# Ordering of the Pool engine's mask construction in the attention and pooling setup

A Trainium2 kernel in raw Bass, reviewed for correctness before it was run.

## The reference

~~~python
import math
import jax, jax.numpy as jnp
from jax import lax
import numpy as np
D_MODEL = 1024
BATCH = 1
SEQ = 256
DEPTH = 2
CHUNK = 64
WINDOW = 128
WIN_CHUNKS = WINDOW // CHUNK
WIN_KEYS = WIN_CHUNKS * CHUNK
ATTN_WIDTH = D_MODEL // 2
POOL_WIDTH = D_MODEL - ATTN_WIDTH
HEAD_DIM = 64
N_Q_HEADS = ATTN_WIDTH // HEAD_DIM
N_KV_HEADS = 2
Q_PER_KV = N_Q_HEADS // N_KV_HEADS
KV_WIDTH = N_KV_HEADS * HEAD_DIM
POOL_WINDOWS = (2, 4, 8, 16)
N_POOL_GROUPS = len(POOL_WINDOWS)
POOL_GROUP_WIDTH = POOL_WIDTH // N_POOL_GROUPS
IN_WIDTH = ATTN_WIDTH + 2 * KV_WIDTH + POOL_WIDTH
D_FF = 2816
N_EXPERTS = 8
TOP_K = 2
N_DENSE = (DEPTH + 1) // 2
N_MOE = DEPTH // 2
RMS_EPS = 1e-6
kernel_name = "hybrid_swa_sink_pool_moe_sandwich"
def rms_norm(x, g):
    xf = x.astype(jnp.float32)
    y = xf * lax.rsqrt(jnp.mean(xf * xf, axis=-1, keepdims=True) + RMS_EPS)
    return (y * g.astype(jnp.float32)).astype(x.dtype)
def alibi_slopes(n_heads):
    h = jnp.arange(1, n_heads + 1, dtype=jnp.float32)
    return jnp.exp2(-8.0 * h / n_heads)
def window_attention(q, k, v, sinks):
    B, S = q.shape[0], q.shape[1]
    nc = S // CHUNK
    qb = q.reshape(B, nc, CHUNK, N_KV_HEADS, Q_PER_KV, HEAD_DIM)
    def windows(a):
        a = a.reshape(B, nc, CHUNK, N_KV_HEADS, HEAD_DIM)
        a = jnp.pad(a, ((0, 0), (WIN_CHUNKS - 1, 0), (0, 0), (0, 0), (0, 0)))
        return jnp.concatenate([a[:, j:j + nc] for j in range(WIN_CHUNKS)], axis=2)
    kw, vw = windows(k), windows(v)
    scores = jnp.einsum('bnqkgd,bnskd->bnkgqs', qb, kw).astype(jnp.float32) * (HEAD_DIM ** -0.5)
    qi = jnp.arange(CHUNK)
    kj = jnp.arange(WIN_KEYS)
    dist = jnp.abs(qi[:, None] + (WIN_CHUNKS - 1) * CHUNK - kj[None, :]).astype(jnp.float32)
    slopes = alibi_slopes(N_Q_HEADS).reshape(N_KV_HEADS, Q_PER_KV)
    scores = scores - slopes[:, :, None, None] * dist
    key_pos = (jnp.arange(nc)[:, None] - (WIN_CHUNKS - 1)) * CHUNK + kj[None, :]
    valid = key_pos >= 0
    scores = jnp.where(valid[None, :, None, None, None, :], scores, -jnp.inf)
    sink = jnp.broadcast_to(sinks.astype(jnp.float32).reshape(N_KV_HEADS, Q_PER_KV, 1, 1),
                            scores.shape[:-1] + (1,))
    probs = jax.nn.softmax(jnp.concatenate([scores, sink], axis=-1), axis=-1)[..., :-1]
    o = jnp.einsum('bnkgqs,bnskd->bnqkgd', probs.astype(vw.dtype), vw)
    return o.reshape(B, S, N_Q_HEADS * HEAD_DIM)
def multiscale_pool(u, pool_w, pool_scale):
    B, S, _ = u.shape
    uf = u.astype(jnp.float32)
    cs0 = jnp.pad(jnp.cumsum(uf, axis=1), ((0, 0), (1, 0), (0, 0)))
    pos = jnp.arange(1, S + 1, dtype=jnp.float32)
    outs = []
    for g, w in enumerate(POOL_WINDOWS):
        sl = slice(g * POOL_GROUP_WIDTH, (g + 1) * POOL_GROUP_WIDTH)
        hi = cs0[:, 1:, sl]
        lo = jnp.pad(cs0[:, :S + 1 - w, sl], ((0, 0), (w - 1, 0), (0, 0)))
        count = jnp.minimum(pos, float(w))[None, :, None]
        outs.append((hi - lo) / count - uf[:, :, sl])
    pooled = jnp.stack(outs, axis=2).astype(u.dtype)
    y = jnp.einsum('bsgc,gcd->bsgd', pooled, pool_w).reshape(B, S, POOL_WIDTH)
    return y * pool_scale
def swiglu(t, w_gate, w_up, w_down):
    return (jax.nn.silu(t @ w_gate) * (t @ w_up)) @ w_down
def moe_swiglu(h, w_router, w_gate, w_up, w_down):
    B, S, Dm = h.shape
    t = h.reshape(B * S, Dm)
    logits = (t @ w_router).astype(jnp.float32)
    top_vals, top_idx = lax.top_k(logits, TOP_K)
    top_w = jax.nn.softmax(top_vals, axis=-1)
    gates = jnp.sum(jax.nn.one_hot(top_idx, N_EXPERTS, dtype=jnp.float32) * top_w[..., None], axis=1)
    out = jnp.zeros((B * S, Dm), dtype=jnp.float32)
    for e in range(N_EXPERTS):
        ye = swiglu(t, w_gate[e], w_up[e], w_down[e]).astype(jnp.float32)
        out = out + gates[:, e:e + 1] * ye
    return out.astype(h.dtype).reshape(B, S, Dm)
def setup_inputs(seed: int = 0) -> dict:
    key = jax.random.key(seed)
    ks = jax.random.split(key, 20)
    f = jnp.float32
    def nrm(k, shape, fan_in):
        return jax.random.normal(k, shape, f) * (fan_in ** -0.5)
    def gain(k, shape):
        return 1.0 + 0.1 * jax.random.normal(k, shape, f)
    return {
        "x": jax.random.normal(ks[0], (BATCH, SEQ, D_MODEL), f),
        "pre_mix_gain": gain(ks[1], (DEPTH, D_MODEL)),
        "w_in": nrm(ks[2], (DEPTH, D_MODEL, IN_WIDTH), D_MODEL),
        "attn_sinks": jax.random.normal(ks[3], (DEPTH, N_Q_HEADS), f),
        "pool_w": nrm(ks[4], (DEPTH, N_POOL_GROUPS, POOL_GROUP_WIDTH, POOL_GROUP_WIDTH), POOL_GROUP_WIDTH),
        "pool_scale": gain(ks[5], (DEPTH, POOL_WIDTH)),
        "attn_out_gain": gain(ks[6], (DEPTH, ATTN_WIDTH)),
        "pool_out_gain": gain(ks[7], (DEPTH, POOL_WIDTH)),
        "w_out": nrm(ks[8], (DEPTH, D_MODEL, D_MODEL), D_MODEL),
        "post_mix_gain": gain(ks[9], (DEPTH, D_MODEL)),
        "pre_ffn_gain": gain(ks[10], (DEPTH, D_MODEL)),
        "post_ffn_gain": gain(ks[11], (DEPTH, D_MODEL)),
        "dense_w_gate": nrm(ks[12], (N_DENSE, D_MODEL, D_FF), D_MODEL),
        "dense_w_up": nrm(ks[13], (N_DENSE, D_MODEL, D_FF), D_MODEL),
        "dense_w_down": nrm(ks[14], (N_DENSE, D_FF, D_MODEL), D_FF),
        "moe_router": nrm(ks[15], (N_MOE, D_MODEL, N_EXPERTS), D_MODEL),
        "moe_w_gate": nrm(ks[16], (N_MOE, N_EXPERTS, D_MODEL, D_FF), D_MODEL),
        "moe_w_up": nrm(ks[17], (N_MOE, N_EXPERTS, D_MODEL, D_FF), D_MODEL),
        "moe_w_down": nrm(ks[18], (N_MOE, N_EXPERTS, D_FF, D_MODEL), D_FF),
    }
def reference(x, pre_mix_gain, w_in, attn_sinks, pool_w, pool_scale, attn_out_gain, pool_out_gain,
              w_out, post_mix_gain, pre_ffn_gain, post_ffn_gain, dense_w_gate, dense_w_up,
              dense_w_down, moe_router, moe_w_gate, moe_w_up, moe_w_down):
    B, S, _ = x.shape
    for l in range(DEPTH):
        h = rms_norm(x, pre_mix_gain[l])
        proj = h @ w_in[l]
        q = proj[..., :ATTN_WIDTH].reshape(B, S, N_Q_HEADS, HEAD_DIM)
        k = proj[..., ATTN_WIDTH:ATTN_WIDTH + KV_WIDTH].reshape(B, S, N_KV_HEADS, HEAD_DIM)
        v = proj[..., ATTN_WIDTH + KV_WIDTH:ATTN_WIDTH + 2 * KV_WIDTH].reshape(B, S, N_KV_HEADS, HEAD_DIM)
        u = proj[..., ATTN_WIDTH + 2 * KV_WIDTH:]
        ya = window_attention(q, k, v, attn_sinks[l])
        yp = multiscale_pool(u, pool_w[l], pool_scale[l])
        y = jnp.concatenate([rms_norm(ya, attn_out_gain[l]), rms_norm(yp, pool_out_gain[l])], axis=-1)
        y = y @ w_out[l]
        x = x + rms_norm(y, post_mix_gain[l])
        h = rms_norm(x, pre_ffn_gain[l])
        if l % 2 == 0:
            i = l // 2
            f_out = swiglu(h, dense_w_gate[i], dense_w_up[i], dense_w_down[i])
        else:
            i = l // 2
            f_out = moe_swiglu(h, moe_router[i], moe_w_gate[i], moe_w_up[i], moe_w_down[i])
        x = x + rms_norm(f_out, post_ffn_gain[l])
    return x
_drawn_inputs = setup_inputs
def setup_inputs(seed=0):
    import zlib
    import numpy as np
    out = dict(_drawn_inputs(seed))
    spreads = {}
    factors = {}
    for name, (base, spread) in spreads.items():
        noise = np.random.default_rng([zlib.crc32(name.encode()), seed]).standard_normal(out[name].shape)
        drawn = base * np.exp(spread * noise) if base else spread * noise
        out[name] = __import__('jax').numpy.asarray(drawn.astype(out[name].dtype))
    for name, factor in factors.items():
        out[name] = (out[name] * factor).astype(out[name].dtype)
    return out
~~~

## The kernel before

This version failed with a data race:

~~~text
RaceCondition: Serialization hazard (Pool instruction with Q7 core 4 writing SBUF partitions 64-79 then Pool instruction with Q7 core 0 writing SBUF partitions 64-79): the earlier instruction is Pool instruction #19 and engine Pool is only synchronized with Pool instructions through #18 when the current instruction issues; two Q7 cores both reading, or both writing, the same 16 SBUF partitions at the same time can corrupt data and hang the Pool engine (seen on trn2 hardware). Make the Pool engine wait for the earlier instruction's completion before it issues the current one.
Earlier instruction:
I-1647 :  PL TensorScalarAffineSelect wait:S[masks_made]>=7 out=[dt.float32@u_rows_set+512:[[1024, 128], [1, 512]]] in=[R[Pool_zero], dt.float32@u_rows_set+512:[[1024, 128], [1, 512]]] base=1 pattern=[[0, 4], [1, 128]] channel_multiplier=-1 compare_op=AluOpType.is_gt fill_value=nan  update:S[masks_made]++1
Current instruction:
I-1650 :  PL Memset out=[dt.float32@u_rows_set+65664:[[1024, 64], [1, 64]]] mode=Const constant=1900671690  update:S[masks_made]++1
~~~

Parts that the change does not touch are left out, as marked.

~~~python
from contextlib import ExitStack
import concourse.bass as bass
from concourse import mybir
F32 = mybir.dt.float32
F32R = mybir.dt.float32r
I32 = mybir.dt.int32
ACT = mybir.ActivationFunctionType
ALU = mybir.AluOpType
AX = mybir.AxisListType
P = 128
EPS = 1e-6
CHUNK = 64
HEAD_DIM = 64
N_HEADS = 8
POOL_WINDOWS = (2, 4, 8, 16)
PAD = 16
FAR = 1e30
NOT_CHOSEN = -4096.0
PRE_MIX, POOL, ATTN, POST_MIX, PRE_FFN, POST_FFN = range(6)
T_MIX, T_OUT, T_FFN = range(3)
B_GU, B_TP, B_MISC, B_Y = 0, 2, 3, 4
B_HT, B_XG = 6, 7
B_XT = {T_MIX: (2, 4), T_OUT: (4, 6), T_FFN: (4, 6)}
B_KV, B_U, B_Q, B_KT, B_POOLED, B_POOL_OUT = (0, 2), (1, 0), (3, 7), 6, (1, 0), 1
B_SCORES0, B_SCORES1, B_ATTN, B_OUT = 4, (2, 6), (4, 2), (0, 2)
AW = HEAD_DIM + 1
def build_trunk(nc, x, pre_mix_gain, w_in, attn_sinks, pool_w, pool_scale, attn_out_gain, pool_out_gain, w_out,
                post_mix_gain, pre_ffn_gain, post_ffn_gain, dense_w_gate, dense_w_up, dense_w_down, moe_router,
                moe_w_gate, moe_w_up, moe_w_down, out):
    _, S, D = x.shape
    DEPTH = w_in.shape[0]
    E, _, F = moe_w_gate.shape[1:]
    KT = D // P
    TT = S // P
    FC = 256
    NCH = F // FC
    HALF = D // 2
    NG = len(POOL_WINDOWS)
    QM = HALF // P
    assert (S, D, TT, KT, DEPTH) == (256, 1024, 2, 8, 2) and NCH * FC == F and NCH % 2 == 1 and E % 2 == 0
    W_IN_USES, W_OUT_USES = 3, 2
    MIX_USES = W_IN_USES + W_OUT_USES
# ... lines 43 to 46 left out
    NORMS = []
# ... lines 48 to 55 left out
    PIECES = 2 * NCH
    WIDE = 2 * FC
    CHUNKS = (NCH + 1) // 2
    PIECE0 = 2 * use_ffn(1)
    HIDDEN0 = TT * NCH
    BANK_LEN = 512
# ... lines 62 to 83 left out
    tok_dram = nc.dram_tensor("tok_rows", [S, D], F32)
    y_dram = nc.dram_tensor("y_rows", [(E - 1) * P, D], F32)
    with ExitStack() as ctx:
        def sb(name, shape, dt=F32, at=ctx):
            return at.enter_context(nc.sbuf_tensor(name, shape, dt))
        def sem(name):
            return ctx.enter_context(nc.semaphore(name))
# ... lines 91 to 103 left out
        gains = [sb(f"gains{i}", [P, D]) for i in range(3)]
        pool_w_sb = sb("pool_w_sb", [P, NG, P])
        ident = sb("ident", [P, P])
        eps = sb("eps", [P, 1])
# ... lines 108 to 110 left out
        sinks = sb("sinks", [P, DEPTH, N_HEADS])
        recip_count = sb("recip_count", [P, NG, PAD])
        spare = sb("spare", [P, 4])
        overflow = sb("overflow", [1, 2], I32)
# ... lines 115 to 119 left out
        slopes = sb("slopes", [P, N_HEADS, P], F32R, at=mix)
        means0 = sb("means0", [P, NG, P], at=mix)
        means1 = sb("means1", [P, NG, P], at=mix)
        means_prev = sb("means_prev", [P, NG, PAD], at=mix)
        v_rows = sb("v_rows", [P, TT, 2, AW], at=mix)
        probs0 = sb("probs0", [P, N_HEADS, P], at=mix)
        u_rows = sb("u_rows", [P, TT, HALF], at=mix)
        pooled_t = sb("pooled_t", [P, TT, NG, P], at=mix)
        junk = sb("junk", [P, HALF], mybir.dt.bfloat16, at=mix)
        row_max = sb("row_max", [P, TT, N_HEADS], at=mix)
# ... lines 130 to 137 left out
        far = u_rows[:, 0, 0:P + 3 * CHUNK]
        band = u_rows[:, 1, :].rearrange("p (g s) -> p g s", g=NG)
        def scores_at(t, s):
            if t == 0:
# ... lines 142 to 201 left out
        ps = ctx.enter_context(nc.psum_tensor("ps", [P, 8, 512], F32))
# ... lines 203 to 217 left out
        const_made = sem("const_made")
        masks_made = sem("masks_made")
        attn_const_made = sem("attn_const_made")
        zeros_made = sem("zeros_made")
# ... lines 222 to 317 left out
        GAIN_BYTES = {ATTN: 32, POOL: 16}
# ... lines 319 to 322 left out
            return chunk * TT + t
        def ffn_steps(eng, step, tail):
            for c in (0, 1):
                step(c, use_ffn(0) + c, c)
            with eng.Fori(0, (NCH - 3) // 2) as m:
                for c in (2, 3):
                    step(c, m * 2 + (use_ffn(0) + c), m * 2 + c, m)
            step(NCH - 1, use_ffn(0) + NCH - 1, NCH - 1)
            tail(NCH - 1)
        def piece(parity, h, columns=None):
            if columns is None:
                return (slice(None), parity, slice(h * KT // 2, (h + 1) * KT // 2))
            return (slice(None), parity, slice(None), slice(columns, columns + FC))
        U_ORDER = [(0, 0), (1, 0), (0, 1), (1, 1)]
        M_KV, M_U0, M_Q0, M_Q1, M_U1A, M_U1B, M_OUT0A, M_OUT0B, M_OUT1A, M_OUT1B = range(2 * MIX_USES)
        def mix_piece(l, m):
            slot, h = use_mix(l, m // 2) % 2, m % 2
            if m < M_U1A:
                return slot, h, (slice(None), slot, slice(None), slice(h * FC, (h + 1) * FC))
            if m < M_OUT0A:
                return slot, h, (slice(None), slot, slice(h * KT // 2, (h + 1) * KT // 2), slice(0, FC))
            return slot, h, (slice(None), slot, slice(h * KT // 2, (h + 1) * KT // 2))
        def mix_count(l, m):
            return 2 * use_mix(l, 0) + m + 1
        block = ctx.enter_context(nc.Block())
        @block.sync
        def _(sp):
            def free_piece(use, h):
                if not (isinstance(use, int) and use < 2):
                    sp.wait_ge(gu_lo_done, use * 2 + (h - 3))
            W_IN_COLUMNS = {M_KV: HALF, M_U0: HALF + 2 * P, M_Q0: 0, M_Q1: FC, M_U1A: HALF + 4 * P, M_U1B: HALF + 4 * P}
            def load_mix(l, m):
                slot, h, _ = mix_piece(l, m)
                base = 2 * use_mix(l, 0)
                if m in (M_KV, M_U0):
                    free = base - 2
                elif m in (M_Q0, M_Q1):
                    free = base
                elif m in (M_U1A, M_U1B):
                    free = mix_count(l, M_KV)
                elif m in (M_OUT0A, M_OUT0B):
                    free = mix_count(l, M_Q1)
                else:
                    free = mix_count(l, M_U1B)
                if free > 0:
                    sp.wait_ge(gu_lo_done, free)
                k0, kn = (0, KT) if m < M_U1A else (h * KT // 2, KT // 2)
                if m < M_U1A:
                    to, c0, n = slice(h * FC, (h + 1) * FC), W_IN_COLUMNS[m], FC
                elif m < M_OUT0A:
                    to, c0, n = slice(0, FC), W_IN_COLUMNS[m], FC
                else:
                    to, c0, n = slice(0, WIDE), (m - M_OUT0A) // 2 * WIDE, WIDE
                w = w_in[l] if m < M_OUT0A else w_out[l]
                for k in (k0, k0 + kn // 2):
                    sp.dma_start(raw_gu[:, slot, k:k + kn // 2, to],
                                 w[k * P:(k + kn // 2) * P, c0:c0 + n].rearrange("(k p) n -> p k n", p=P)
                                 ).then_inc(gu_loaded[slot][h], 16)
            def load_gate_up(w_gate, w_up, use, parity, cols, after_mix=False):
                for h in range(2):
                    free_piece(use, 1 if after_mix else h)
                    k0 = h * KT // 2
                    for n, w in enumerate((w_gate, w_up)):
                        sp.dma_start(raw_gu[:, parity, k0:k0 + KT // 2, n * FC:(n + 1) * FC],
                                     w[k0 * P:(k0 + KT // 2) * P, cols].rearrange("(k p) n -> p k n", p=P)
                                     ).then_inc(gu_loaded[parity][h], 16)
            def free_down(chunk):
                if not (isinstance(chunk, int) and chunk < 2):
                    sp.wait_ge(d_lo_done, chunk * 2 - 2)
            def load_down(w_down, rows_of_chunk, d_parity):
                sp.dma_start(raw_d[:, d_parity, :, :], w_down[rows_of_chunk, :].rearrange("(k p) n -> p k n", p=P)
                             ).then_inc(d_loaded[d_parity], 16)
            def load_network(w_gate, w_up, w_down, use0, load_next):
                def gate_up(c, m=None):
                    c_at = c if m is None else m * 2 + c
                    load_gate_up(w_gate, w_up, use0 + c_at, (use0 + c) % 2, bass.ds(c_at * FC, FC), after_mix=c == 1)
                def down(c, m=None):
                    c_at = c if m is None else m * 2 + c
                    free_down(c_at)
                    load_down(w_down, bass.ds(c_at * FC, FC), c % 2)
                gate_up(1)
                for c in (0, 1):
                    down(c)
                    gate_up(c + 2)
                with sp.Fori(0, (NCH - 5) // 2) as m:
                    for c in (2, 3):
                        down(c, m)
                        gate_up(c + 2, m)
                down(NCH - 3)
                gate_up(NCH - 1)
                down(NCH - 2)
                load_next()
                down(NCH - 1)
            def expert_rows(w, e):
                return w[0, e].rearrange("k n -> k n") if isinstance(e, int) else \
                    w[0, bass.ds(e, 1)].rearrange("a k n -> (a k) n")
            def load_piece(i, q, e, j):
                n = piece_of(i, q, j) + PIECE0
                slot = piece_slot(q, j)
                if isinstance(n, int) and n < PIECE0 + 4:
                    sp.wait_ge(gu_lo_done, n - n % 2 - 2)
                else:
                    sp.wait_ge(gu_lo_done, n - 3)
                if j < PIECES - 2:
                    k0, kn, c0 = (j % 4) * 2, 2, (j // 4) * WIDE
                else:
                    k0, kn, c0 = (j - (PIECES - 2)) * KT // 2, KT // 2, F - FC
                cn = 4 * FC // kn
                to = flat_piece(raw_gu, slot).rearrange("p (k w c) -> p k w c", k=kn, w=2)
                for part, w in enumerate((moe_w_gate, moe_w_up)):
                    sp.dma_start(to[:, :, part, :], expert_rows(w, e)[k0 * P:(k0 + kn) * P, c0:c0 + cn]
                                 .rearrange("(k p) n -> p k n", p=P)).then_inc(gu_loaded[slot // 2][slot % 2], 16)
            def load_expert(i, q, e, after):
                for r in range(NCH):
                    free_down(down_of(i, q, r))
                    load_down(expert_rows(moe_w_down, e), slice(r * FC, (r + 1) * FC), down_slot(q, r))
                    for j in (2 * r + 7, 2 * r + 8):
                        if j < PIECES:
                            load_piece(i, q, e, j)
                        elif after is not None:
                            load_piece(i, q + 1, after, j - PIECES)
            for m in range(2 * MIX_USES):
                load_mix(0, m)
            u = use_ffn(0)
            load_gate_up(dense_w_gate[0], dense_w_up[0], u, u % 2, slice(0, FC), after_mix=True)
            def load_first_mix():
                load_mix(1, M_KV)
                load_mix(1, M_U0)
            load_network(dense_w_gate[0], dense_w_up[0], dense_w_down[0], u, load_first_mix)
            for m in range(M_Q0, 2 * MIX_USES):
                load_mix(1, m)
            for j in range(4):
                load_piece(0, 0, 0, j)
            for t in range(TT):
                sp.wait_ge(rows_ready, tr_id(1, T_FFN, t) + 1)
                sp.dma_start(tok_dram[t * P:(t + 1) * P, :], rows[:, t, :]).then_inc(tok_stored, 16)
            for j in range(4, 7):
                load_piece(0, 0, 0, j)
            for e in range(E):
                load_expert(0, e, e, e + 1 if e + 1 < E else None)
            sp.wait_ge(slots_ready, 1)
            count = sp.value_load(overflow[0:1, 0:1], min_val=0, max_val=S)
            with sp.If(count > P):
                sp.wait_ge(early_summed, TT)
                for t in range(TT):
                    sp.dma_start(rows[:, t, :], tok_dram[t * P:(t + 1) * P, :]).then_inc(rows_reloaded, 16)
                with sp.Fori(0, E // 2) as i:
                    for q in (E, E + 1):
                        e = i * 2 + (q - E)
                        for j in range(7):
                            load_piece(i, q, e, j)
                        load_expert(i, q, e, None)
            for t in range(TT):
                sp.wait_ge(x_updated, TT * (2 * DEPTH - 1) + t + 1)
                sp.dma_start(out[0, t * P:(t + 1) * P, :], x_res[:, t, :]).then_inc(out_stored, 16)
            sp.wait_ge(out_stored, 16 * TT)
        @block.gpsimd
        def _(pool):
            pool.memset(ident[:], 0.0).then_inc(const_made, 1)
            pool.memset(eps[:], EPS).then_inc(const_made, 1)
            pool.wait_ge(const_made, 2)
            pool.affine_select(out=ident[:], in_=ident[:], compare_op=ALU.not_equal, fill=1.0, base=0,
                               pattern=[[-1, P]], channel_multiplier=1).then_inc(const_made, 1)
            pool.iota(recip_count[:], pattern=[[0, NG], [1, PAD]], base=1, channel_multiplier=0,
                      allow_small_or_imprecise_dtypes=True).then_inc(const_made, 1)
            pool.dma_start(sinks[:].rearrange("p l h -> p (l h)"),
                           attn_sinks.rearrange("(a l) h -> a (l h)", a=1).broadcast_to([P, DEPTH * N_HEADS])
                           ).then_inc(sinks_loaded, 16)
            def load_gain(n):
                s, l, what = gain_plan[n]
                fill = gain_of(l, what)[1]
                if fill:
                    _, lf, former = [g for g in gain_plan[:n] if g[0] == s][-1]
                    pool.wait_ge(*{PRE_MIX: (rows_ready, tr_id(lf, T_MIX, 1) + 1),
                                   POOL: (pool_scaled, TT * (lf + 1)),
                                   ATTN: (rows_ready, tr_id(lf, T_OUT, 1) + 1),
                                   POST_MIX: (x_updated, TT * (2 * lf + 1)),
                                   PRE_FFN: (rows_ready, tr_id(lf, T_FFN, 1) + 1),
                                   POST_FFN: (x_updated, TT * (2 * lf + 2))}[former])
                wide = lambda g: g[l:l + 1, :].broadcast_to([P, g.shape[1]])
                if what == ATTN:
                    pool.dma_start(gains[s][:, 0:HALF], wide(attn_out_gain)).then_inc(gain_loaded[s], 16)
                    pool.dma_start(gains[s][:, HALF:D], wide(pool_out_gain)).then_inc(gain_loaded[s], 16)
                elif what == POOL:
                    pool.dma_start(gains[s][:, 0:HALF], wide(pool_scale)).then_inc(gain_loaded[s], 16)
                else:
                    g = {PRE_MIX: pre_mix_gain, POST_MIX: post_mix_gain, PRE_FFN: pre_ffn_gain,
                         POST_FFN: post_ffn_gain}[what]
                    pool.dma_start(gains[s][:], wide(g)).then_inc(gain_loaded[s], 16)
            def make_masks():
                pool.iota(far[:, 0:P], pattern=[[-1, P]], base=0, channel_multiplier=1,
                          allow_small_or_imprecise_dtypes=True).then_inc(masks_made, 1)
                pool.iota(far[:, P:P + 3 * CHUNK], pattern=[[-1, 3 * CHUNK]], base=CHUNK, channel_multiplier=1,
                          allow_small_or_imprecise_dtypes=True).then_inc(masks_made, 1)
                pool.memset(band[:], 1.0).then_inc(masks_made, 1)
                for g, w in enumerate(POOL_WINDOWS):
                    pool.memset(means_prev[:, g, :], 1.0 / w).then_inc(masks_made, 1)
                pool.wait_ge(masks_made, 3 + NG)
                pool.affine_select(out=band[:], in_=band[:], compare_op=ALU.is_gt, fill=0.0, base=1,
                                   pattern=[[0, NG], [1, P]], channel_multiplier=-1).then_inc(masks_made, 1)
                pool.memset(far[0:CHUNK, CHUNK:P], FAR).then_inc(masks_made, 1)
                pool.memset(far[0:CHUNK, P + 2 * CHUNK:P + 3 * CHUNK], FAR).then_inc(masks_made, 1)
                pool.memset(far[CHUNK:P, P:P + CHUNK], FAR).then_inc(masks_made, 1)
                pool.wait_ge(masks_made, 7 + NG)
                for g, w in enumerate(POOL_WINDOWS):
                    pool.affine_select(out=band[:, g, :], in_=band[:, g, :], compare_op=ALU.is_gt, fill=0.0, base=w,
                                       pattern=[[-1, P]], channel_multiplier=1).then_inc(masks_made, 1)
                    pool.affine_select(out=means_prev[:, g, :], in_=means_prev[:, g, :], compare_op=ALU.is_gt, fill=0.0,
                                       base=w - P, pattern=[[-1, PAD]], channel_multiplier=1).then_inc(masks_made, 1)
                pool.memset(v_rows[:, :, :, HEAD_DIM:AW], 1.0).then_inc(masks_made, 1)
            def make_zeros(l):
                if l:
                    pool.wait_ge(d_used, NCH)
                pool.memset(probs1[:, :, 0:CHUNK], 0.0).then_inc(zeros_made, 1)
            load_gain(0)
            make_masks()
            make_zeros(0)
            for n in (1, 2):
                load_gain(n)
            pool.dma_start(pool_w_sb[:], pool_w[0].rearrange("g c d -> c g d")).then_inc(pool_w_loaded, 16)
            for n in range(3, 6):
                load_gain(n)
            pool.wait_ge(pool_mm, TT)
            pool.dma_start(pool_w_sb[:], pool_w[1].rearrange("g c d -> c g d")).then_inc(pool_w_loaded, 16)
            for n in range(6, 9):
                load_gain(n)
            make_zeros(1)
            for n in range(9, 12):
                load_gain(n)
            pool.wait_ge(rows_ready, tr_id(1, T_OUT, 1) + 1)
            pool.dma_start(router_raw[:], moe_router[0].rearrange("(k p) e -> p k e", p=P)
                           ).then_inc(router_loaded, 16)
            pool.iota(slot_iota[:], pattern=[[1, P]], base=0, channel_multiplier=0,
                      allow_small_or_imprecise_dtypes=True).then_inc(ffn_const_made, 1)
            pool.memset(ones[:], 1.0).then_inc(ffn_const_made, 1)
            pool.memset(before[:], 1.0).then_inc(ffn_const_made, 1)
            pool.memset(tie[:], 1.0).then_inc(ffn_const_made, 1)
            pool.memset(slot[:], NOT_CHOSEN).then_inc(ffn_const_made, 1)
            pool.iota(tok_iota[:], pattern=[[P, TT], [0, 2]], base=0, channel_multiplier=1,
                      allow_small_or_imprecise_dtypes=True).then_inc(ffn_const_made, 1)
            pool.iota(dest0[:], pattern=[[0, TT], [P, E - 1]], base=1, channel_multiplier=0,
                      allow_small_or_imprecise_dtypes=True).then_inc(ffn_const_made, 1)
            pool.wait_ge(ffn_const_made, 7)
            pool.affine_select(out=before[:], in_=before[:], compare_op=ALU.is_gt, fill=0.0, base=0,
                               pattern=[[1, P]], channel_multiplier=-1).then_inc(ffn_const_made, 1)
            pool.affine_select(out=tie[:], in_=tie[:], compare_op=ALU.is_gt, fill=0.0, base=0,
                               pattern=[[1, E], [-1, E]], channel_multiplier=0).then_inc(ffn_const_made, 1)
            def gather(to, table, index):
                return pool.indirect_dma_start(to, None, table, bass.IndirectOffsetOnAxis(ap=index, axis=0))
            pool.wait_ge(tok_stored, 16 * TT)
            pool.wait_ge(tok_row_ready, 1)
            gather(picked[:], tok_dram[:, :], tok_row[:, 0:1]).then_inc(picked_loaded, 16)
            pool.wait_ge(tok_row_ready, 2)
            pool.wait_ge(picked_turned, 2)
            gather(picked[:], tok_dram[:, :], tok_row[:, 1:2]).then_inc(picked_loaded, 16)
            for e in range(E):
                if e + 2 < E:
                    pool.wait_ge(picked_turned, 2 * (e + 2))
                    gather(picked[:], tok_dram[:, :], tok_row[:, e + 2:e + 3]).then_inc(picked_loaded, 16)
                if e == E - 1:
                    break
                pool.wait_ge(y_copied, e + 1)
                pool.dma_start(y_dram[e * P:(e + 1) * P, :], y_sb[:]).then_inc(y_stored, 16)
            pool.wait_ge(back_ready, 1)
            pool.wait_ge(y_stored, 16 * (E - 1))
            for t in range(TT):
                gather(acc[:, t, :], y_dram[:, :], back_row[:, 1, t:t + 1]).then_inc(early_loaded, 16)
            for t in range(TT):
                gather(rows[:, t, :], y_dram[:, :], back_row[:, 0, t:t + 1]).then_inc(early_loaded, 16)
        @block.scalar
        def _(act):
            for t in range(TT):
                act.dma_start(x_res[:, t, :], x[0, t * P:(t + 1) * P, :]).then_inc(x_loaded[t], 16)
            def split_gu(c, use, parity, h, level, columns=None):
                act.wait_ge(gu_loaded[parity][h], level)
                act.wait_ge(gu_used, c - 1)
                at = piece(parity, h, columns)
                act.copy(hi_gu[at], raw_gu[at]).then_inc(gu_hi_done, 1)
            def split_mix(l, m):
                slot, h, at = mix_piece(l, m)
                act.wait_ge(gu_loaded[slot][h], 32 * (use_mix(l, m // 2) // 2 + 1))
                if m in (M_Q0, M_Q1) and l:
                    act.wait_ge(gu_used, NCH)
                elif m in (M_U1A, M_U1B):
                    act.wait_ge(kv_mm, TT * (l + 1))
                elif m in (M_OUT0A, M_OUT0B):
                    act.wait_ge(q_mm, 2 * (l + 1))
                elif m in (M_OUT1A, M_OUT1B):
                    act.wait_ge(u_mm, 2 * TT * (l + 1))
                act.copy(hi_gu[at], raw_gu[at]).then_inc(gu_hi_done, 1)
            def split_first(l, j):
                if l:
                    split_piece(0, 0, j)
                    return
                use = use_ffn(0) + j // 2
                act.wait_ge(gu_loaded[use % 2][j % 2], 32 * (use // 2 + 1))
                act.wait_ge(*((w_out_used, 1) if j < 2 else (out_mm, TT)))
                at = piece(use % 2, j % 2)
                act.copy(hi_gu[at], raw_gu[at]).then_inc(gu_hi_done, 1)
            def norm(idx, src, junk_out, n):
                act.activation(junk_out, src, ACT.Square, accum_out=sum_sq[:, idx:idx + 1]).then_inc(sq_done, 1)
                act.wait_ge(sq_done, idx + 1)
                act.activation(root[:, idx:idx + 1], sum_sq[:, idx:idx + 1], ACT.Sqrt, scale=1.0 / n,
                               bias=eps[:, 0:1]).then_inc(root_done, 1)
            def transposed(l, n, t):
                act.wait_ge(tr_done, tr_id(l, n, t) + 1)
                act.copy(xt_hi[:, :, t * P:(t + 1) * P],
                         banks(B_XT[n][t], 2).rearrange("p (k s) -> p k s", k=KT)).then_inc(xt_hi_done, 1)
            def copy_kv(l, t):
                act.wait_ge(kv_mm, TT * l + t + 1)
                act.copy(k_rows[:, t, :, :, :], ps[:, B_KV[t], 0:P].rearrange("p (g a d) -> p g a d", g=2, a=1)
                         .broadcast_to([P, 2, 2, HEAD_DIM])).then_inc(kv_copied, 1)
                act.copy(v_rows[:, t, :, 0:HEAD_DIM], ps[:, B_KV[t], P:2 * P].rearrange("p (g d) -> p g d", g=2)
                         ).then_inc(kv_copied, 1)
            def copy_q(l, n):
                act.wait_ge(q_mm, 2 * l + n + 1)
                act.copy(q_t[:, 2 * n:2 * n + 2, :], ps[:, B_Q[n], :].rearrange("p (m s) -> p m s", m=2)
                         ).then_inc(q_copied, 1)
            def copy_u(l, t):
                act.wait_ge(u_mm, 2 * TT * l + U_ORDER.index((1, t)) + 1)
                act.wait_ge(attn_const_made, 1)
                act.copy(u_rows[:, t, :], ps[:, B_U[t], :]).then_inc(u_copied, 1)
            def copy_pooled(l, t):
                act.wait_ge(pooled_mm, TT * l + t + 1)
                act.copy(pooled_t[:, t, :, :], ps[:, B_POOLED[t], :].rearrange("p (g s) -> p g s", g=NG)
                         ).then_inc(pooled_copied, 1)
            def softmax(l, t):
                nk = (P, 3 * CHUNK)[t]
                act.wait_ge(top_ready, TT * l + t + 1)
                for s in range(N_HEADS):
                    act.activation(probs[t][:, s, t * CHUNK:t * CHUNK + nk], scores_at(t, s), ACT.Exp,
                                   bias=neg_top[:, t, s:s + 1], scale=HEAD_DIM ** -0.5).then_inc(exp_done, 1)
                act.wait_ge(gap_ready, TT * l + t + 1)
                act.activation(sink_exp[:, t, :], sink_gap[:, t, :], ACT.Exp).then_inc(sink_exp_done, 1)
            def copy_probs(l, t):
                act.wait_ge(probs_turned, TT * l + t + 1)
                b0, n = ((B_SCORES0, 1), (B_SCORES1[0], 2))[t]
                act.copy(probs[t][:, 0:4, :], banks(b0, n).rearrange("p (h k) -> p h k", h=4)
                         ).then_inc(probs_copied_a, 1)
            def head_norms(l, t):
                for n in (ATTN, POOL):
                    if n == POOL:
                        act.wait_ge(pool_scaled, TT * l + t + 1)
                    else:
                        act.wait_ge(attn_scaled, TT * l + t + 1)
                    c0 = HALF if n == POOL else 0
                    norm(norm_id(l, n, t), rows[:, t, c0:c0 + HALF], junk[:], HALF)
            def pre_mix(l, t):
                if l:
                    act.wait_ge(x_updated, TT * (2 * l - 1) + t + 1)
                else:
                    act.wait_ge(x_loaded[t], 16)
                norm(norm_id(l, PRE_MIX, t), x_res[:, t, :], rows[:, t, :], D)
            def post_mix(l, t):
                act.wait_ge(out_mm, TT * l + t + 1)
                norm(norm_id(l, POST_MIX, t), banks(B_OUT[t], 2), rows[:, t, :], D)
            def pre_ffn(l, t):
                act.wait_ge(x_updated, TT * 2 * l + t + 1)
                norm(norm_id(l, PRE_FFN, t), x_res[:, t, :], rows[:, t, :], D)
            def post_ffn(t):
                act.wait_ge(*((ffn_tile0, 1) if t == 0 else (d_used, NCH)))
                norm(norm_id(0, POST_FFN, t), banks(B_Y + 2 * t, 2), rows[:, t, :], D)
            def mixing(l):
                if l == 0:
                    act.activation(spare[:, 1:2], eps[:, 0:1], ACT.Sqrt)
                    for t in range(TT):
                        pre_mix(l, t)
                    split_mix(l, M_KV)
                    transposed(l, T_MIX, 0)
                    split_mix(l, M_U0)
                    transposed(l, T_MIX, 1)
                    split_mix(l, M_Q0)
                    split_mix(l, M_Q1)
                else:
                    split_mix(l, M_Q0)
                    for t in range(TT):
                        post_ffn(t)
                    for t in range(TT):
                        pre_mix(l, t)
                    transposed(l, T_MIX, 0)
                    split_mix(l, M_Q1)
                    transposed(l, T_MIX, 1)
                copy_kv(l, 0)
                copy_kv(l, 1)
                split_mix(l, M_U1A)
                split_mix(l, M_U1B)
                copy_q(l, 0)
                act.wait_ge(k_turned, l + 1)
                act.copy(k_t[:], ps[:, B_KT, :].rearrange("p (g s) -> p g s", g=2)).then_inc(k_copied, 1)
                copy_q(l, 1)
                split_mix(l, M_OUT0A)
                copy_u(l, 0)
                split_mix(l, M_OUT0B)
                softmax(l, 0)
                copy_pooled(l, 0)
                copy_probs(l, 0)
                act.wait_ge(zeros_made, l + 1)
                softmax(l, 1)
                head_norms(l, 0)
                copy_u(l, 1)
                transposed(l, T_OUT, 0)
# ... lines 724 to 911 left out
        def _(pe):
# ... lines 913 to 979 left out
            def pool_means(l, t):
                pe.wait_ge(u_copied, TT * l + t + 1)
                for g in range(NG):
                    c = slice(g * P, (g + 1) * P)
                    o = ps[:, B_POOLED[t], c]
# ... lines 985 to 988 left out
            def pool_products(l, t):
                pe.wait_ge(pooled_copied, TT * l + t + 1)
                pe.wait_ge(pool_w_loaded, 16 * (l + 1))
                if t:
                    pe.wait_ge(pool_scaled, TT * l + 1)
                for g in range(NG):
                    last = pe.matmul(ps[:, B_POOL_OUT, g * P:(g + 1) * P], pooled_t[:, t, g, :], pool_w_sb[:, g, :],
                                     start=True, stop=True)
# ... lines 997 to 1014 left out
            def mixing(l):
# ... lines 1016 to 1029 left out
                pe.wait_ge(attn_const_made, 1)
                pe.wait_ge(masks_made, 4 + NG + 4 + 2 * NG)
                pe.wait_ge(k_copied, l + 1)
                pe.wait_ge(q_copied, 2 * (l + 1))
# ... lines 1034 to 1297 left out
        def _(dve):
# ... lines 1299 to 1341 left out
            def make_constants():
# ... lines 1343 to 1346 left out
                for s in range(N_HEADS):
                    h = (s % 4) * 2 + s // 4
                    slope = 2.0 ** (-8.0 * (h + 1) / N_HEADS)
                    dve.tensor_scalar(slopes[:, s, :], ident[:], -slope * HEAD_DIM ** 0.5, None, ALU.mult)
                dve.wait_ge(masks_made, 7 + NG + 2 * NG)
                dve.scalar_tensor_tensor(dist[:], far, -1.0, far, ALU.mult, ALU.max)
                for g, w in enumerate(POOL_WINDOWS):
                    link(dve.scalar_tensor_tensor(means1[:, g, :], band[:, g, :], 1.0 / w, ident[:], ALU.mult, ALU.subtract))
                link(dve.tensor_copy(means0[:], means1[:]))
                own = ident[:, 0:PAD].rearrange("p (a s) -> p a s", a=1).broadcast_to([P, NG, PAD])
                link(dve.tensor_tensor(means0[:, :, 0:PAD], band[:, :, 0:PAD], recip_count[:], ALU.mult))
                dve.tensor_tensor(means0[:, :, 0:PAD], means0[:, :, 0:PAD], own, ALU.subtract
# ... lines 1359 to 1693 left out
_INS = ["x", "pre_mix_gain", "w_in", "attn_sinks", "pool_w", "pool_scale", "attn_out_gain", "pool_out_gain", "w_out",
        "post_mix_gain", "pre_ffn_gain", "post_ffn_gain", "dense_w_gate", "dense_w_up", "dense_w_down",
        "moe_router", "moe_w_gate", "moe_w_up", "moe_w_down"]
def kernel(**inputs):
# ... lines 1698 to 1702 left out
    for name in _INS:
        a = np.ascontiguousarray(inputs[name])
        arrays[f"in_{name}"] = a
        args.append(nc.dram_tensor(f"in_{name}", a.shape, mybir.dt.from_np(a.dtype), kind="ExternalInput").ap())
    out = nc.dram_tensor("out_0", arrays["in_x"].shape, F32, kind="ExternalOutput").ap()
# ... lines 1708 to 1711 left out
~~~

## The change

`make_masks` builds the ALiBi distance table `far` and the pooling band `band` in the two halves of `u_rows`, with iotas, memsets and affine selects on the Pool engine. The change makes Pool wait for the first in-place select over `band` to complete before it fills the masked blocks of `far` with `FAR`. The half-height memsets then start only after the full-height select has left every Q7 core, which answers the reported serialization hazard.

~~~diff
--- before.py
+++ after.py
@@ -519,8 +519,9 @@
                     pool.memset(means_prev[:, g, :], 1.0 / w).then_inc(masks_made, 1)
                 pool.wait_ge(masks_made, 3 + NG)
                 pool.affine_select(out=band[:], in_=band[:], compare_op=ALU.is_gt, fill=0.0, base=1,
                                    pattern=[[0, NG], [1, P]], channel_multiplier=-1).then_inc(masks_made, 1)
+                pool.wait_ge(masks_made, 4 + NG)
                 pool.memset(far[0:CHUNK, CHUNK:P], FAR).then_inc(masks_made, 1)
                 pool.memset(far[0:CHUNK, P + 2 * CHUNK:P + 3 * CHUNK], FAR).then_inc(masks_made, 1)
                 pool.memset(far[CHUNK:P, P:P + CHUNK], FAR).then_inc(masks_made, 1)
                 pool.wait_ge(masks_made, 7 + NG)
~~~

## The check

The check is the build for the chip, then a run in the instruction-level simulator with its race detector on. The run must end, and the outputs must be finite and agree with the reference within bounds. The ways it can end:

A. it passes
B. a data race: two accesses to the same memory (SBUF, PSUM or DRAM) that nothing orders, a PSUM bank conflict among them
C. a semaphore race: a wait that different increments can meet, or an increment or clear that is not ordered with a wait and can change what the wait sees
D. deadlock or hang: instructions wait on each other for ever, whether the build finds the cycle, the simulator stops, or the run times out
E. NaN or inf turns up in an output or on the way
F. wrong values: finite, but they differ from the reference by more than the check allows
G. a read of memory that was never written or still holds another tile's data, or an access out of bounds
H. the build refuses the kernel: no space, an operand or instruction that the hardware rules do not allow, or a check of the builder such as low-precision accumulation
I. the chip stops the program with an error

## The review, before the run

**The reported pair.** The select over `band[:]` covers 128 partitions, so core 4 writes partitions 64-79. The message gives an output offset of 65664 with a row of 1024, which is partition 64, column 128. That is `pool.memset(far[CHUNK:P, P:P + CHUNK], FAR)`. By the message, core 0 serves partitions 64-79 there, so cores are counted from the start partition. The byte ranges are disjoint, but two cores may write one 16-partition group. The Trainium skill, "GPSIMD Engine Reference", says consecutive Pool instructions are no barrier between cores and that a wait on the producer's semaphore is needed where one reads partitions that a different core wrote.

**Counts on `masks_made`, NG = 4.**
- Two iotas, the band memset and four `means_prev` memsets give 7. `wait_ge(masks_made, 3 + NG)` is 7.
- The select over `band` gives 8. The new `wait_ge(masks_made, 4 + NG)` is 8, so it needs exactly that select.
- Three `far` memsets give 11. `wait_ge(masks_made, 7 + NG)` is 11.
- Eight selects give 19. DVE waits for `7 + NG + 2 * NG` = 19.
- The `v_rows` memset gives 20. PE waits for `4 + NG + 4 + 2 * NG` = 20.

No increment was added, so every later threshold keeps its meaning. Only Pool increments this semaphore. At the new wait, all eight increments come from instructions already issued, so it cannot hang and no other increment can satisfy it. DVE's 19 relies on Pool finishing in order, because the `v_rows` memset may already be queued. Each core works in order and an instruction completes when all cores have, so 19 means the last select.

**Remaining hazards among the memsets.** The first two write partitions 0-63 with cores 0-3. The third writes 64-127 with cores 0-3. They share no partition group. The next full-height selects put core 4 back on 64-79, but the wait for 11 precedes them. Instructions before the band select are covered by the wait for 7.

**Other Pool compute.** The visible memsets, iotas and selects on `ident`, `recip_count`, `v_rows`, `probs1`, `before`, `tie` and `slot` slice no partition range. The `far[CHUNK:P, ...]` memset is the only visible compute output starting above partition 0. Some FFN constant shapes are hidden, but their `[:]` operands start at partition 0 if allocated as whole tensors.

**Reuse of `u_rows`.** `far` and `band` are views of it. `copy_u` waits `attn_const_made` before overwriting it, and DVE reads both views only after 19. The increment of `attn_const_made` is in omitted lines but appears to follow the last read of `band`. The extra Pool delay only moves these waits later.

**Layout and values.** Tile 0 masks keys 64-127 for queries 0-63. Tile 1 holds keys 64-255, so it masks columns 128-191 for the first 64 queries and 0-63 for the rest. This matches the reference's two-chunk window. `max(-far, far)` gives the absolute distance. The constant 1900671690 is 1e30, and the scaled penalty stays finite, so Exp gives 0. Band keeps `s >= p` and `s < p + w`, which is right. `v_rows` has its ones column set, and `copy_kv` writes the other columns.

**Initialisation.** The iotas cover all 320 columns of `far`, and memsets cover `band` and `means_prev` before their selects.

**Least trust.** The earlier run stopped around Pool instruction 20, so everything later is unproven by that run. The FFN aliases, the `picked` gathers and the overflow branch are only partly visible. The gathers wait on `tok_row_ready` and `picked_turned`, and the result gathers on `y_stored`. No concrete fault appears there.

Chances: A 0.74, B 0.12, C 0.03, D 0.03, E 0.01, F 0.04, G 0.01, H 0.01, I 0.01.

Forecast: A

## The result

The version failed with a semaphore race.

~~~text
SemaphoreRace: SP (I-64) increments semaphore 103:gu_loaded0_1 from 32 to 48 and is not ordered after Activation (I-1783)'s wait for it >= 32, which can be met by SP (I-54) (incremented it to 16), SP (I-55) (incremented it to 32) and also by SP (I-55) (incremented it to 32) and this update: on hardware the wait may pass after either.
~~~

## The repair

A later version passed the same check. Against the failing version:

~~~diff
--- before.py
+++ after.py
@@ -353,19 +353,19 @@
             W_IN_COLUMNS = {M_KV: HALF, M_U0: HALF + 2 * P, M_Q0: 0, M_Q1: FC, M_U1A: HALF + 4 * P, M_U1B: HALF + 4 * P}
             def load_mix(l, m):
                 slot, h, _ = mix_piece(l, m)
                 base = 2 * use_mix(l, 0)
                 if m in (M_KV, M_U0):
                     free = base - 2
                 elif m in (M_Q0, M_Q1):
                     free = base
                 elif m in (M_U1A, M_U1B):
-                    free = mix_count(l, M_KV)
+                    free = mix_count(l, M_U0)
                 elif m in (M_OUT0A, M_OUT0B):
                     free = mix_count(l, M_Q1)
                 else:
                     free = mix_count(l, M_U1B)
                 if free > 0:
                     sp.wait_ge(gu_lo_done, free)
                 k0, kn = (0, KT) if m < M_U1A else (h * KT // 2, KT // 2)
                 if m < M_U1A:
                     to, c0, n = slice(h * FC, (h + 1) * FC), W_IN_COLUMNS[m], FC
~~~

## Why

**The lines at fault.** They lie in `load_mix` and `split_mix`, outside the change. Each weight piece is loaded by two DMAs, each doing `.then_inc(gu_loaded[slot][h], 16)`. `mix_piece` gives `slot = use_mix(l, m // 2) % 2` and `h = m % 2`. `use_mix` is not printed, but `mix_count` counts two pieces per use, so uses within a layer are consecutive. `M_U0` (m = 1) and `M_U1B` (m = 5) are therefore two uses apart, with the same slot and h = 1. Both count on the same semaphore, taken here to be the message's `gu_loaded0_1`.

**What the load waited for.** Before loading `M_U1A` or `M_U1B`, SP waits with `free = mix_count(l, M_KV)`. For layer 0, taking `use_mix(0, 0)` as 0, this is `gu_lo_done >= 1`, which by its name means that `M_KV` has been consumed. On that reading it is sufficient for the bytes. `M_U1A` and `M_U1B` go to columns `slice(0, FC)`, where `M_KV` was. `M_U0` sits in columns FC to 2·FC and is not overwritten. It is not sufficient for the semaphore that `M_U1B` shares with `M_U0`.

**Order of events.**
- SP issues the two `M_U0` DMAs, I-54 and I-55, which should take the semaphore to 32.
- ACT splits `M_KV`, then runs `transposed(l, T_MIX, 0)`, which waits on `tr_done`. Only then does `split_mix(l, M_U0)` wait for `32 * (use_mix(l, m // 2) // 2 + 1)`, which is 32. This is Activation I-1783.
- Meanwhile `gu_lo_done` can reach 1, and SP may issue `M_U1A` and `M_U1B`.
- The first `M_U1B` DMA, I-64, takes the semaphore from 32 to 48. Nothing orders it after ACT's wait.

The instruction numbers agree if each wait takes a number. `M_Q0` is 56-57 and `M_Q1` is 58-59, neither with a wait. `M_U1A` is wait 60 and DMAs 61-62. `M_U1B` is wait 63 and DMA 64.

A level of 32 can thus come from I-54 plus I-55, or from I-55 plus I-64 while I-54 is still outstanding. Those are the two sets of increments in the message.

`M_U1A` does not have the same fault. It shares a semaphore with `M_KV`, and `M_KV` is what SP waited for. The two output pairs wait on `M_Q1` and `M_U1B`, the last piece of the slot's previous use.

**The repair.** `free = mix_count(l, M_U0)` makes SP wait for `gu_lo_done >= 2`. The code that increments it is not printed. By the names and by `mix_count`, the second increment follows the processing of `M_U0`, which follows ACT's high-part copy and so ACT's wait. I-64 is then issued only after the wait has passed. On that reading this is a cure, because the mixed count can no longer arise. It adds no cycle: `M_U0` depends on neither `M_U1A` nor `M_U1B`, and the repaired version passed. One cost is that `M_U1A`, which did not need it, also waits for the later count.

**What is unrelated.** The added `pool.wait_ge(masks_made, 4 + NG)` neither causes nor removes this fault. The faulty `free` line is the same in both versions, and the earlier Pool error stopped the run first. The repair leaves the Pool wait in place and that version passed, so the Pool hazard is closed as well.

**Not settled.** Layer 1 uses the same line. Whether its `M_U0` split could also have been overtaken depends on omitted code, and no run shows it.

## On a chip

Harm is possible on a chip: the Trainium skill, "DMA: Bandwidth & Descriptors", reports that when two in-flight DMAs share a semaphore, the later one's early completions can fill the count, so the wait passes before the earlier data has landed. Here ACT would then copy a part of `M_U0` that has not arrived, giving wrong weights. That needs an `M_U0` DMA to be still outstanding when `M_U1B`'s DMA is under way, and no run above shows that timing.

## The review in hindsight

The review's account of the changed Pool line was right: the hazard, the counts 8, 11, 19 and 20, and the meaning of the new wait all held. It also saw that the earlier run had stopped early, "so everything later is unproven by that run."

The step that went wrong came next: "The FFN aliases, the `picked` gathers and the overflow branch are only partly visible." Distrust went to partly hidden code, while the weight loader on SP, printed apart from helpers such as `use_mix`, is not mentioned. Neither `gu_loaded` nor `gu_lo_done` appears in the review. "Only Pool increments this semaphore" was said of `masks_made` alone, and C was given 0.03.

The printed code was enough to raise the fault. Listing the loads that increment `gu_loaded[0][1]` in layer 0, with `use_mix(0, 0)` taken as 0, gives first `M_U0` and then `M_U1B`. Asking which line holds `M_U1B` back until `split_mix(l, M_U0)` has passed its wait leads to `free = mix_count(l, M_KV)`. That is count 1, while `M_U0` is count 2. The branches beside it wait for the last piece of the slot's previous use, so this one stands out. ACT's order, with `transposed(l, T_MIX, 0)` between the two splits, shows that the gap is real.

## What to carry to other kernels

When DMAs into one buffer share a completion semaphore, check two orders for each later load: that its bytes are free, and that, for every earlier wait on that semaphore, the wait has passed or the issuing engine has waited for all the DMAs it counts, before the later load can increment. A load into other columns can satisfy the first and break the second. When a change removes an early checker error, the unchanged code behind it has not been proven by that run, so list every semaphore with more than one producing DMA there as well.
